# A change to a kernel

A Trainium2 kernel in raw Bass. Each change is traced through the code before it is run; then its result is given, and at the end why.

## The inputs

From the reference program:

~~~python
D_MODEL = 1024
BATCH = 1
SEQ = 256
DEPTH = 2
N_MEM = 256
XA_HEADS = 4
XA_HD = D_MODEL // XA_HEADS
W_A = D_MODEL
H_A = 8
HD_A = W_A // H_A
CONV_A = 4
C_RG = 8.0
W_B = D_MODEL // 2
POOL_WINDOWS = (2, 4, 8, 16)
G_B = len(POOL_WINDOWS)
HD_B = W_B // G_B
IN_AB = 2 * W_A + W_B
OUT_AB = W_A + W_B
CONV_C = 31
D_FF = 3 * D_MODEL
CONV_F = 3
EPS = 1e-6
N_EVEN = (DEPTH + 1) // 2
N_ODD = DEPTH // 2
DEPTH_2 = 1
HEAD_DIM = 64
BLOCK = 128
DIL_PATTERNS = ((128, 1), (512, 4), (2048, 16))
N_DIL_GROUPS = 3
DIL_HEADS_PER_GROUP = 8
DIL_HEADS = N_DIL_GROUPS * DIL_HEADS_PER_GROUP
DIL_WIDTH = DIL_HEADS * HEAD_DIM
DIL_MERGED = DIL_HEADS_PER_GROUP * HEAD_DIM
SWA_WINDOW = 128
SWA_Q_HEADS = 16
SWA_KV_HEADS = 2
SWA_Q_WIDTH = SWA_Q_HEADS * HEAD_DIM
SWA_KV_WIDTH = SWA_KV_HEADS * HEAD_DIM
IN_WIDTHS = (DIL_WIDTH, DIL_WIDTH, DIL_WIDTH, SWA_Q_WIDTH, SWA_KV_WIDTH, SWA_KV_WIDTH, D_MODEL, D_MODEL)
IN_WIDTH = sum(IN_WIDTHS)
MOE_GROUPS = 4
EXPERTS_PER_GROUP = 8
def setup_inputs(seed=0):
    out = dict(first_inputs(seed))
    for name, value in second_inputs(seed + 1).items():
        if name != "x":
            out[name + "_2"] = value
    return out
def setup_inputs(seed=0):
    import zlib
    import numpy as np
    out = dict(_drawn_inputs(seed))
    spreads = {}
    factors = {'a_gate_x_b': 8.0,
     'a_gate_a_b': 8.0,
     'c_norm': 8.501,
     'c_b_pw1': 14.597,
     'c_ln_b': 7.907,
     'c_b_pw2': 2.7,
     'xa_norm': 8.0,
     'xa_mem_norm': 6.512,
     'f_dw_b': 8.106,
     'b_group_2': 8.0,
     'b_router_2': 2.939,
     'c_dw_b': 8.0,
     'c_ln_g': 3.129}
    for name, (base, spread) in spreads.items():
        noise = np.random.default_rng([zlib.crc32(name.encode()), seed]).standard_normal(out[name].shape)
        drawn = base * np.exp(spread * noise) if base else spread * noise
        out[name] = __import__('jax').numpy.asarray(drawn.astype(out[name].dtype))
    for name, factor in factors.items():
        out[name] = (out[name] * factor).astype(out[name].dtype)
    return out
~~~

## The kernel

This version passes the check below. Parts that the changes do not touch are left out, as marked.

~~~python
from contextlib import ExitStack, contextmanager
import numpy as np
import concourse.bass as bass
from concourse import mybir
F32 = mybir.dt.float32
F32R = mybir.dt.float32r
ACT = mybir.ActivationFunctionType
ALU = mybir.AluOpType
AX = mybir.AxisListType
P = 128
T = 256
TT = T // P
D = 1024
KC = D // P
SLAB = 1024
EPS = 1e-6
NEG = -1e30
FF = 3 * D
FJ = FF // P
NE = 32
DE = 512
CAP = 64
# ... lines 23 to 29 stand in the diff
HALF = RAW // 2
SPLIT = 4
AHEAD = 3
# ... lines 33 to 39 stand in the diff
    S0[_name] = _n
    _n += _k
NSLAB = _n
COLS = [("ab_norm", 8), ("a_conv_w", 8 * CONV_A), ("a_conv_b", 8), ("a_gate_x_b", 8), ("a_gate_a_b", 8),
# ... lines 44 to 53 left out
USES, USE0 = [], {}
def _uses(name, who):
    USE0[name] = len(USES)
# ... lines 57 to 107 left out
    return sum(1 for w in USES[:u + 1] if w == who)
MM0 = {}
_n = 0
for _name, _k in (("x0", len(_attn_uses(XH))), ("x1", len(_attn_uses(XH))), ("attn2", sum(1 for _k in A2 if _k[0] != "fill"))):
# ... lines 112 to 118 stand in the diff
ACCS = {n: i for i, n in enumerate(["about", "wo0", "f0", "pw2", "wo1", "f1", "brd", "brs", "wout", "moe"])}
KB = 1024
MAP = [("raw", 48), ("wh", 16), ("wl", 16), ("x", 8), ("ah", 8), ("al", 8), ("mh", 8), ("ml", 8),
       ("yh", 12), ("yl", 12), ("arena", 46), ("konst", 6.5), ("cols", 3.25), ("tmp", 7), ("memr", 1)]
# ... lines 123 to 135 left out
SHORT0, SHORT1 = -(-S0["win"] // RAW) * RAW, S0["moe"] // RAW * RAW
def slot_of(s):
    return s % (HALF if SHORT0 <= s < SHORT1 else RAW)
def fills_of(s):
    if s < SHORT0:
        return s // RAW + 1
    if s < SHORT1:
        return SHORT0 // RAW + (s - SHORT0) // HALF + 1
    return s // RAW + 1 + ((SHORT1 - SHORT0) // HALF - (SHORT1 - SHORT0) // RAW if s % RAW < HALF
                           else -((SHORT1 - SHORT0) // RAW))
def back_to_same(s):
# ... lines 147 to 152 stand in the diff
    def __add__(self, k):
        return At(self.base + k, self.step, self.i)
    def of(self, f):
        a = f(self.base)
        if self.i is None:
            return a
        return self.i * (f(self.base + self.step) - a) + a
class Program:
    def __init__(self, eng, chain):
        self.eng, self.chain, self.count, self.last, self.before = eng, chain, {}, None, []
    def done(self, ins, sem=None):
        sem = self.chain if sem is None else sem
        if self.last is not None:
            self.before = self.before[-1:] + [(self.last, self.count[self.last.name])]
        ins.then_inc(sem, 1)
        base, k = self.count.get(sem.name, (None, 0))
        self.count[sem.name] = (base, k + 1)
        self.last = sem
    def fence(self, back=0):
        if self.last is not None:
            sem, (base, k) = self.before[-back] if back else (self.last, self.count[self.last.name])
            self.eng.wait_ge(sem, k if base is None else base + k)
# ... lines 175 to 177 left out
        before = {s.name: self.count.get(s.name, (None, 0))[1] for s in raised}
# ... lines 179 to 187 left out
        self.last = last
def program(nc, stream, cols_in, konst_in, masks_in, x_in, mem_in, router_in, out):
    ctx = ExitStack()
    with ctx:
        first_free = (nc.sbuf_base + 63) // 64 * 64
        def sb(name, where, at_kb, shape, dt=F32):
            return nc.alloc_sbuf_tensor_at(name, shape, dt, offset=first_free + OFF[where] + int(at_kb * KB))
        sems = {}
        def S(name):
            if name not in sems:
                sems[name] = ctx.enter_context(nc.semaphore(name))
            return sems[name]
        raw = sb("raw", "raw", 0, [P, RAW, SLAB])
# ... lines 201 to 205 left out
        mh = sb("mh", "mh", 0, [P, KC, T], F32R)
        ml = sb("ml", "ml", 0, [P, KC, T], F32R)
        yh = sb("yh", "yh", 0, [P, 12, T], F32R)
        yl = sb("yl", "yl", 0, [P, 12, T], F32R)
        mem = sb("mem_t", "yh", 4, [P, KC, T])
# ... lines 211 to 215 left out
        sq = sb("sq", "arena", 0, [P, KC, T])
        k_t = sb("k_t", "arena", 8, [P, KC, T])
        v_m = sb("v_m", "arena", 16, [P, TT, D])
        z = sb("z", "arena", 24, [P, 20, T])
        xr = sb("xr", "ah", 0, [P, KC, T])
        a_t = sb("a_t", "al", 0, [P, KC, T])
# ... lines 222 to 228 stand in the diff
        uf = sb("uf", "arena", 29, [P, 2, T])
        hid = sb("hid", "arena", 31, [P, 2, T])
        q2 = sb("q2", "arena", 0, [P, 20, T])
        k2 = sb("k2", "arena", 20, [P, 13, T])
# ... lines 233 to 250 left out
        zeros = sb("zeros", "arena", 45, [P, T], F32R)
# ... lines 252 to 263 left out
        ones = sb("ones", "tmp", 0, [P, P])
# ... lines 265 to 268 left out
        ms, rcol, mhalf = sm[:, 0:2], sm[:, 2:4], sm[:, 4:6]
# ... lines 270 to 274 left out
        pw = [ctx.enter_context(nc.psum_tensor(f"pw{n}", [P, 512], F32)) for n in range(4)]
        acc = [ctx.enter_context(nc.psum_tensor(f"acc{n}", [P, 512], F32)) for n in range(4)]
        def acc_of(n):
            return acc[n // 2][:, (n % 2) * T:(n % 2) * T + T]
        def col(name, n=0, step=0, i=None):
            if i is None:
                return cols[:, C0[name] + n:C0[name] + n + 1]
            return cols[:, bass.ds(i * step + (C0[name] + n), 1)]
        raw_in = [S(f"raw_in{n}") for n in range(RAW)]
        w_hi, w_lo_v, w_lo_p = S("w_hi"), S("w_lo_vector"), S("w_lo_pool")
        slab_done, mm_done = S("slab_done"), S("products_done")
        empty_v, empty_a = S("bank_emptied_vector"), S("bank_emptied_scalar")
        acc_full, acc_out = S("sum_full"), S("sum_taken")
        sq_ready, stat_full, ms_ready = S("squares"), S("sums_full"), S("mean_square")
        rstd_ready, diag_ready, bc_full = S("rstd_column"), S("diagonal"), S("spread_full")
        rstd_b_ready = S("rstd_spread")
        pair_hi, pair_lo = S("a_hi"), S("a_lo")
# ... lines 292 to 300 stand in the diff
            eng.wait_ge(slab_done, s.of(lambda n: n + 1))
        def wait_emptied(eng, u):
            eng.wait_ge(empty_v if USES[u] == "v" else empty_a, emptied(u))
        def wait_acc(eng, phase, n):
            n |= 1
            if n < KC - 1:
                eng.wait_ge(acc_full, (KC - 1) * ACCS[phase] + n + 1)
            else:
                wait_slab(eng, At(S0[phase] + dict(PHASES)[phase] - 1))
        def wait_new_x(eng, phase, c):
# ... lines 311 to 318 stand in the diff
            return S0["moe"] + (24 * p - 8 if p else 0)
        def moe_schedule(prog, raised, last, period):
            period(0, None)
# ... lines 322 to 332 left out
        @block.sync
        def _(sp):
            def load(s, d=None):
# ... lines 336 to 342 stand in the diff
                if b == SHORT1 + HALF:
                    sp.wait_ge(S("attn2_hi"), len(HEADS2))
                src = stream[d.base] if d.i is None else \
                    stream[bass.ds(d.i * d.step + d.base, 1), :, :].rearrange("a p n -> (a p) n")
                sp.dma_start(raw[:, slot_of(b), :], src).then_inc(raw_in[slot_of(b)], 16)
# ... lines 348 to 356 stand in the diff
                for j in range(RAW):
                    load(At(SHORT0 + RAW + j, RAW, i))
            for s in range(SHORT1, S0["moe"]):
                load(At(s))
# ... lines 361 to 371 left out
            sp.wait_ge(S("overflow_known"), 1)
            over = sp.value_load(overflow[0:1, 0:1], min_val=0, max_val=1)
            with sp.If(over > 0):
                wait_slab(sp, At(NSLAB - 1))
                with sp.Fori(0, NE) as i:
                    sp.wait_ge(S("dense_down"), i + 1)
# ... lines 378 to 380 left out
            sp.wait_ge(S("x_final"), KC)
            sp.dma_start(out, x[:]).then_inc(S("out_done"), 16)
            sp.wait_ge(S("out_done"), 16)
        @block.scalar
# ... lines 385 to 394 stand in the diff
                for c in range(KC):
                    ready(c)
                    A.done(act.activation(sq[:, c, :], src[:, c, :], ACT.Square), sq_ready)
                    if gain is not None:
                        A.done(act.activation(ah[:, c, :], src[:, c, :], ACT.Copy, scale=col(gain, c)), pair_hi)
# ... lines 400 to 403 left out
            act.dma_start(mem[:], mem_in).then_inc(S("mem_in"), 16)
# ... lines 405 to 420 left out
            for n in range(20):
# ... lines 422 to 424 left out
                if 12 <= n:
                    wait_emptied(act, USE0["abin"] + 4 + n - 12)
# ... lines 427 to 435 left out
            for n in range(4):
                split(At(gate_slab(n) + AHEAD))
                for h in (2 * n, 2 * n + 1):
# ... lines 439 to 444 left out
                    A.done(act.activation(t[2 + h % 2][:], pw[u % 4][:, T:2 * T], ACT.Tanh, bias=hba[:, h:h + 1],
                                          scale=0.5), empty_a)
                    A.fence()
                    A.done(act.activation(a_t[:, h, :], t[2 + h % 2][:], ACT.Exp, bias=n4sp[:, h:h + 1],
                                          scale=n4sp[:, h:h + 1]))
                    A.done(act.activation(z[:, 8 + h, :], t[2 + h % 2][:], ACT.Tanh, bias=p4sp[:, h:h + 1],
                                          scale=p4sp[:, h:h + 1]), S("gates_through"))
# ... lines 452 to 465 left out
            def cross(l):
                name, n_u = f"x{l}", USE0[f"x{l}"]
                for h in range(XH + 1):
                    if h < XH:
                        for qt in range(TT):
                            r, b = 2 * h + qt, pw[(n_u + x_score(h) + qt) % 4]
                            act.wait_ge(S(name + "_max"), r + 1)
                            A.done(act.activation(prob[:, h % 2, qt, :], b[:, 0:T], ACT.Exp,
                                                  bias=nmax[:, qt:qt + 1], accum_out=den[:, qt:qt + 1]), empty_a)
# ... lines 475 to 486 left out
            def glu(name, J):
                base = S0[name]
                def step(j, i=None):
# ... lines 490 to 494 left out
                    act.wait_ge(S(name + "_conv"), (jj + 1).of(lambda n: n))
# ... lines 496 to 498 left out
                    act.wait_ge(S(name + "_hidden"), (jj + 1).of(lambda n: n))
# ... lines 500 to 513 left out
            squares(x, lambda c: wait_new_x(act, "about", c), "xa_norm0")
# ... lines 515 to 517 left out
            squares(x, lambda c: wait_new_x(act, "wo0", c), "f_norm0")
            act.dma_start(mem[:], mem_in).then_inc(S("mem_again"), 16)
            glu("f0", FJ)
            squares(x, lambda c: wait_new_x(act, "f0", c), "c_norm")
            def glu_tanh(c):
# ... lines 523 to 556 stand in the diff
            cross(1)
            row_splits("wo1")
            squares(x, lambda c: wait_new_x(act, "wo1", c), "f_norm1")
            glu("f1", FJ)
            squares(x, lambda c: wait_new_x(act, "f1", c))
            squares(x, lambda c: act.wait_ge(S("x_normed"), c + 1), "g_mix")
            for n in range(46):
                split(At(S0["win"] + n + AHEAD))
            for m in range(len(HEADS2) + 1):
# ... lines 566 to 574 left out
                if m < len(HEADS2):
                    kind, h = HEADS2[m]
                    for qt in range(TT):
# ... lines 578 to 581 left out
                        if kind == "s":
                            A.done(act.activation(esink[:, qt:qt + 1], col("sinks", h), ACT.Exp,
                                                  bias=nmax[:, qt:qt + 1]))
# ... lines 585 to 588 left out
                if 1 <= m <= 8:
                    for _, n in fill2(m - 1):
                        wait_emptied(act, USE0["attn2"] + A2["fill", n])
                        A.done(act.activation(gt[:, n - 46, :], gt[:, n - 46, :], ACT.Tanh, scale=0.5),
                               S("mix_gates"))
                if m >= 1:
                    kind, h = HEADS2[m - 1]
                    key = ("mix", m - 1)
                    c, half = mixed_at(kind, h)
# ... lines 598 to 609 left out
            for j in range(4):
                act.wait_ge(S("h_turned"), j + 1)
                A.done(act.activation(htok_hi[:, j // 2, 512 * (j % 2):512 * (j % 2) + 512], pw[j][:, :], ACT.Copy,
                                      scale=rcol[:, j // 2:j // 2 + 1]), S("h_turned_hi"))
# ... lines 614 to 633 left out
            def turned_out(p):
                act.wait_ge(S("hidden_turned"), (p + 1).of(lambda n: n))
                A.done(act.activation(ht[:], pw[2][:, :].rearrange("p (n s) -> p n s", n=4), ACT.Copy),
                       S("hidden_turned_out"))
            def back_out(p):
                act.wait_ge(S("slots_turned"), (p + 1).of(lambda n: n))
                A.done(act.activation(back[:, p.base % 2, :], pw[3][:, 0:T], ACT.Copy), S("slots_turned_out"))
            def period(p, i):
# ... lines 642 to 652 left out
                if p:
                    act.wait_ge(S("hidden_done"), pp.of(lambda n: n))
# ... lines 655 to 667 left out
            with act.If(over > 0):
                with act.Fori(0, NE) as i:
# ... lines 670 to 674 left out
                    for n in range(2):
                        act.activation(dense_turned[:, 2 * n:2 * n + 2, :],
                                       pw[n][:, :].rearrange("p (c t) -> p c t", c=2), ACT.Copy) \
                            .then_inc(S("dense_turned"), 1)
            squares(x, lambda c: wait_new_x(act, "moe", c))
        @block.gpsimd
# ... lines 681 to 689 stand in the diff
                for k in range(n):
                    split(At(s + k + AHEAD))
            def rstd(name, mean=False):
                pool.wait_ge(ms_ready, NORMS[name] + 1)
                G.fence()
                if mean:
                    G.done(pool.tensor_copy(rcol, ms), rstd_ready)
                else:
                    G.done(pool.tensor_tensor(rcol, ms, mhalf, ALU.pow), rstd_ready)
# ... lines 699 to 702 left out
            for n in range(20):
# ... lines 704 to 706 left out
                if n in (7, 10, 13, 16):
                    g = (n - 7) // 3
                    wait_emptied(pool, USE0["abin"] + g)
                    src = z[:, 16 + g, :]
                    for j in range(g + 1):
# ... lines 712 to 715 left out
                        src = dst
# ... lines 717 to 733 left out
            def glu(name, J):
                base = S0[name]
                def step(j, i=None):
# ... lines 737 to 743 left out
                    pool.wait_ge(S(name + "_hid_hi"), (jj + 1).of(lambda n: n))
# ... lines 745 to 755 left out
            glu("f0", FJ)
            pool.wait_ge(S("mem_again"), 16)
            pool.wait_ge(rstd_b_ready, NORMS["mem"] + 1)
            pool.wait_ge(acc_out, KC * ACCS["f0"] + 1)
# ... lines 760 to 780 stand in the diff
            rstd("f1")
            glu("f1", FJ)
            rstd("final")
            rstd("mix")
            splits(S0["win"], 62 + 20)
            rstd("moe")
            rstd("out")
        @block.vector
# ... lines 789 to 797 stand in the diff
                for k in range(n):
                    split(At(s + k + AHEAD))
            def norm_mean(name, eps=EPS):
                dve.wait_ge(stat_full, NORMS[name] + 1)
                V.fence()
                V.done(dve.tensor_scalar(ms, acc[0][:, 0:2], 1.0 / D, eps, ALU.mult, ALU.add), ms_ready)
            def norm_spread(name, dst):
                dve.wait_ge(rstd_ready, NORMS[name] + 1)
                V.fence()
                for q in range(TT):
                    V.done(dve.tensor_scalar(diag[:, q, :], ident[:], rcol[:, q:q + 1], None, ALU.mult), diag_ready)
                dve.wait_ge(bc_full, spread_no(name))
                V.fence()
                V.done(dve.tensor_copy(dst, acc[0][:, T:2 * T]), rstd_b_ready)
                V.fence()
            def pair_lo_parts(pair, gain):
                for c in range(KC):
                    dve.wait_ge(pair_hi, KC * PAIRS[pair] + c + 1)
                    V.done(dve.scalar_tensor_tensor(al[:, c, :], x[:, c, :], col(gain, c),
                                                    ah[:, c, :].bitcast(F32), ALU.mult, ALU.subtract), pair_lo)
            def take_sums(phase, bias=None):
                for c in range(KC):
# ... lines 820 to 823 left out
                    if bias is None:
                        ins = dve.tensor_tensor(x[:, c, :], acc_of(c), x[:, c, :], ALU.add)
                    else:
                        ins = dve.scalar_tensor_tensor(x[:, c, :], acc_of(c), col(bias, c), x[:, c, :],
                                                       ALU.add, ALU.add)
                    V.done(ins, acc_out)
            def col_out(name, n, dst, scale=None, by=None, slab=None):
# ... lines 831 to 833 left out
                if by is None:
                    ins = dve.tensor_copy(dst, b)
                elif scale is None:
                    ins = dve.tensor_tensor(dst, b, by, ALU.mult)
                else:
                    ins = dve.scalar_tensor_tensor(dst, b, scale, by, ALU.mult, ALU.mult)
                V.done(ins, empty_v)
            dve.memset(ones[:], 1.0).then_inc(S("ones"), 1)
# ... lines 842 to 945 left out
            def values_out(name, half):
                wait_slab(dve, At(S0[name] + 4 * half + 3))
                for q in range(TT):
                    u = USE0[name] + 2 * half + q
                    V.done(dve.tensor_copy(v_m[:, q, half * 512:half * 512 + 512], pw[u % 4][:, :]), empty_v)
# ... lines 951 to 999 left out
            def glu(name, J):
# ... lines 1001 to 1033 left out
                def up(j, jj, s, u):
                    wait_slab(dve, s)
                    if j >= 2:
                        dve.wait_ge(S(name + "_hid_lo"), (jj + -1).of(lambda n: n))
# ... lines 1038 to 1040 left out
                    dve.wait_ge(S(name + "_act"), (jj + 1).of(lambda n: n))
# ... lines 1042 to 1060 left out
            take_sums("wo0")
            normed_pair("f0", "f0", "f_norm0")
            glu("f0", FJ)
            take_sums("f0")
# ... lines 1065 to 1086 stand in the diff
                    for k in ([0, 1, 2] if n == 2 else [n] if n < 16 else []):
                        c, ta, tb = k // 2, t[2 * (k // 2 % 2)][:], t[2 * (k // 2 % 2) + 1][:]
                        V.fence()
                        col_out("pw1", k, tb if k % 2 else ta, by=rstd_b[:])
                        if k % 2:
                            dve.wait_ge(S("glu_tanh"), c + 1)
                            V.done(dve.tensor_scalar(tb, tb, 0.5, 0.5, ALU.mult, ALU.add))
                            V.fence()
                            V.done(dve.scalar_tensor_tensor(hpad[:, c, CONV_C - 1:], ta, col("c_b_pw1", c), tb,
                                                            ALU.add, ALU.mult), S("glu_out"))
# ... lines 1097 to 1124 stand in the diff
            queries(1)
            cross(1)
            splits(S0["wo1"], 8)
            take_sums("wo1")
# ... lines 1129 to 1178 left out
            for m in range(len(HEADS2) + 1):
# ... lines 1180 to 1218 left out
                if m >= 1:
                    kind, h = HEADS2[m - 1]
                    u = USE0["attn2"] + A2["mix", m - 1]
                    c, half = mixed_at(kind, h)
# ... lines 1223 to 1322 left out
            def period(p, i):
# ... lines 1324 to 1335 left out
                if p:
                    dve.wait_ge(S("hidden_turned"), pp.of(lambda n: n))
                dve.wait_ge(S("slot_gates"), (pp + 1).of(lambda n: 2 * n))
# ... lines 1339 to 1370 left out
        def _(pe):
# ... lines 1372 to 1376 left out
            def norm_sums(name, src, ready):
                for c in range(KC):
                    ready(min(c + 1, KC - 1) if c == 0 else c)
                    for q in range(TT):
                        last = pe.matmul(acc[0][:, q:q + 1], src[:, c, q * P:q * P + P], ones[:, 0:1],
# ... lines 1382 to 1389 stand in the diff
                    last = pe.matmul(acc[0][:, T + q * P:T + q * P + P], ones[:], diag[:, q, :], start=True, stop=True)
                last.then_inc(bc_full, 1)
            def drain(u):
                for who, sem in (("v", empty_v), ("a", empty_a)):
                    if u and emptied(u - 1, who):
                        pe.wait_ge(sem, emptied(u - 1, who))
            def col_slab(s, u, hi, lo, wait_n=None, first_ready=None):
# ... lines 1397 to 1403 left out
                last.then_inc(slab_done, 1)
            def col_phase(name, n, hi, lo, ready=None, hook=None, straight=None, s_off=0, u_off=0):
                s0, u0 = S0[name] + s_off, USE0[name] + u_off
                straight = straight or (8 if n == 8 else 4)
                v0 = emptied(u0 - 1, "v") if u0 else 0
                drain(u0)
# ... lines 1410 to 1417 left out
            def row_slab(s, k, first, last):
                wait_split(pe, s)
                for n in range(KC):
                    ins = tile3(acc_of(n), s, n, yh[:, k, :], yl[:, k, :], first and n % 2 == 0, last,
                                skip_group_check=True)
                    if last and n < KC - 1:
                        ins.then_inc(acc_full, 1)
                ins.then_inc(slab_done, 1)
            def row_phase(name, order, ready, norm):
                if ACCS[name]:
                    pe.wait_ge(acc_out, KC * ACCS[name])
                if norm is not None:
                    pe.wait_ge(rstd_b_ready, NORMS[norm] + 1)
                for n, k in enumerate(order):
                    ready(k)
                    row_slab(At(S0[name] + n), k, n == 0, n == len(order) - 1)
            def pair_ready(pair):
                return lambda k: pe.wait_ge(pair_lo, KC * PAIRS[pair] + k + 1)
            def value_slab(s, kk, banks, hi, lo):
                wait_split(pe, s)
                slot = s.base % SPLIT
                for e in range(2):
                    k, w = 2 * kk + e, slice(e * 512, e * 512 + 512)
                    for q in range(TT):
                        dst, tk = banks[q][:, :], slice(q * P, q * P + P)
                        pe.matmul(dst, hi[:, k, tk], wh[:, slot, w], start=(k == 0), stop=False)
# ... lines 1444 to 1454 stand in the diff
                for h in range(XH + 1):
                    if h < XH:
                        for qt in range(TT):
# ... lines 1458 to 1484 left out
            def glu(name, J, pair, hook=None):
                base, u0 = S0[name], USE0[name]
                v0 = emptied(u0 - 1, "v")
                drain(u0)
                def bank_free(j, jj, kind):
                    if j < 2:
                        return
                    pe.wait_ge(empty_v, (jj + -2).of(lambda n: v0 + 2 * n + (1 if kind == "g" else 2)))
                def row(j, jj, s, last=False):
                    pe.wait_ge(S(name + "_hid_lo"), (jj + 1).of(lambda n: n))
# ... lines 1495 to 1528 left out
            def sq_sums_mem():
                pe.wait_ge(rstd_b_ready, NORMS["ab"] + 1)
                sq_sums("mem")
            col_phase("abin", 20, ah, al, pair_ready("abin"), abin_hook, straight=8)
            col_phase("k0", 8, mh, ml, lambda k: pe.wait_ge(S("m_lo"), k + 1))
            for n in range(4):
# ... lines 1535 to 1547 left out
                tile3(pw[u % 4][:, 0:T], s, 4, yh[:, 8 + n, :], yl[:, 8 + n, :], True, True) \
                    .then_inc(slab_done, 1)
                if n == 0:
                    pe.wait_ge(rstd_b_ready, NORMS["mem"] + 1)
                half = n // 2
# ... lines 1553 to 1555 left out
            row_phase("about", [8, 9, 10, 11, 0, 1, 2, 3, 4, 5, 6, 7],
                      lambda k: pe.wait_ge(S("yb_lo"), k - 7) if k >= 8 else pe.wait_ge(S("ya_lo"), k + 1), "mem")
            def spread_hook(name):
                return lambda k=1: norm_spread(name) if k == 1 else None
            def cross_layer(l):
# ... lines 1561 to 1563 left out
                row_phase(f"wo{l}", range(8),
                          lambda k: wait_emptied(pe, USE0[f"x{l}"] + x_turn(k // 2) + 2), f"xa{l}")
                sq_sums(f"f{l}")
                glu(f"f{l}", FJ, f"f{l}", lambda: norm_spread(f"f{l}"))
            cross_layer(0)
# ... lines 1569 to 1584 stand in the diff
            sq_sums("mix")
            col_phase("win", 32, ah, al, pair_ready("win"), spread_hook("mix"))
            for b in range(3):
# ... lines 1588 to 1601 left out
            last.then_inc(slab_done, 1)
# ... lines 1603 to 1611 left out
            def branch_slab(phase, n):
                if n == 0:
                    pe.wait_ge(acc_out, KC * ACCS[phase])
                    if phase == "brd":
                        pe.wait_ge(rstd_b_ready, NORMS["mix"] + 1)
                wait_emptied(pe, n_u + A2["mix", 2 * n + 1 + (8 if phase == "brs" else 0)])
                row_slab(At(S0[phase] + n), n + (4 if phase == "brs" else 0), n == 0,
                         n == dict(PHASES)[phase] - 1)
            for m in range(len(HEADS2) + 1):
                if m < len(HEADS2):
                    kind, h = HEADS2[m]
                    for qt in range(TT):
                        nk = P * (qt + 1)
                        for g in range(groups(kind)):
                            u = n_u + A2["score", m, qt, g]
                            qc, kc, half = heads_at(kind, h, g)
                            wait_emptied(pe, u - 4)
                            pe.matmul(pw[u % 4][:, 0:nk], q2[half:half + 64, qc, qt * P:qt * P + P],
                                      k2[half:half + 64, kc, 0:nk], start=True, stop=True).then_inc(mm_done, 1)
# ... lines 1631 to 1644 left out
                if m >= 1:
# ... lines 1646 to 1648 left out
                    c, half = mixed_at(kind, h)
                    for g in range(G_):
                        va = 512 * g + 64 * h if kind == "d" else 1536 + 64 * (h // 8)
                        dst = pw[u % 4][half:half + 64, :]
                        pe.matmul(dst[:, 0:T], v2[:, 0, va:va + 64], pt2[:, g, 0:T], start=(g == 0), stop=False,
                                  skip_group_check=True)
# ... lines 1655 to 1833 left out
def _channels(v):
    return np.asarray(v).reshape(-1, P).T
def _col_slabs(w):
    k, n = w.shape
    return w.reshape(k // P, P, n // P, P).transpose(2, 1, 0, 3).reshape(n // P, P, SLAB)
def _row_slabs(w):
    return w.reshape(-1, P, SLAB)
def _value_slabs(w):
    return w.reshape(4, 2, P, -1, 512).transpose(3, 0, 2, 1, 4).reshape(-1, P, SLAB)
def _glu_slabs(g, u, d, J):
    out = np.empty((3 * J, P, SLAB), np.float32)
    for j in range(J):
        out[glu_slab(0, J, "g", j)] = g[j]
# ... lines 1847 to 1852 stand in the diff
def _layout(i):
    a = {k: np.asarray(v) for k, v in i.items()}
    w_in = a["ab_w_in"][0]
# ... lines 1856 to 1863 left out
    pw1 = _col_slabs(a["c_w_pw1"][0])
    pw1 = np.stack([pw1[:8], pw1[8:]], 1).reshape(16, P, SLAB)
# ... lines 1866 to 1873 left out
    def ffn(l):
        up = _col_slabs(a["f_w_up"][l])
        return _glu_slabs(up[:FJ], up[FJ:], _row_slabs(a["f_w_down"][l]), FJ)
    both = np.concatenate([a["w_e_gate_2"][0], a["w_e_up_2"][0]], 2).reshape(NE, KC, P, SLAB)
# ... lines 1878 to 1884 stand in the diff
    assert stream.shape == (NSLAB, P, SLAB), stream.shape
    rows = np.broadcast_to
    cols = {"ab_norm": _channels(a["ab_norm"][0]), "a_conv_w": _taps(a["a_conv_w"][0]),
            "a_conv_b": _channels(a["a_conv_b"][0]), "a_gate_x_b": _channels(a["a_gate_x_b"][0]),
# ... lines 1889 to 1896 stand in the diff
            "sinks": rows(a["sinks_2"][0], (P, 16)),
            "r_bias": rows(np.concatenate([a["b_group_2"][0], a["b_router_2"][0]]), (P, 36))}
    for l in range(2):
# ... lines 1900 to 1935 left out
~~~

## The check

Each version is built for the chip and then run in the instruction-level simulator with its race detector on. The run must end, and the outputs must be finite and agree with the reference within bounds. A version can fail by a data race, a semaphore race, a deadlock, NaN or inf, wrong values, a read of memory that it has not written, or a refusal by the build. The simulator fills memory that was never written with NaN and refuses most reads of bytes that still belong to an earlier tile.

## Change 1, to the kernel above

~~~diff
--- before.py
+++ after.py
@@ -23,7 +23,8 @@
 PAIRS_E = NE // 2
 EXPERT = 12
 CONV_A, CONV_C, CONV_F = 4, 31, 3
-POOL_CONV = 2
+CONV_TAPS = 8
+CW = 4 * KC // 2
 XH = 4
 POOLS = (2, 4, 8, 16)
 RAW = 12
@@ -33,7 +34,7 @@
 SLOPES_DIL = [2.0 ** (-8.0 * (h + 1) / 24) for h in range(24)]
 SLOPES_SWA = [2.0 ** (-8.0 * (h + 1) / 16) for h in range(16)]
 PHASES = [("abin", 20), ("k0", 8), ("gv", 12), ("about", 12), ("q0", 8), ("wo0", 8),
-          ("f0", 3 * FJ), ("pw1", 16), ("k1", 8), ("v1", 8), ("pw2", 8), ("q1", 8), ("wo1", 8),
+          ("f0", 3 * FJ), ("pw1", 16), ("k1", 8), ("cw", CW), ("v1", 8), ("pw2", 8), ("q1", 8), ("wo1", 8),
           ("f1", 3 * FJ), ("win", 62), ("brd", 4), ("brs", 8), ("wout", 8), ("moe", EXPERT * NE)]
 S0, _n = {}, 0
 for _name, _k in PHASES:
@@ -112,7 +113,7 @@
     MM0[_name] = _n
     _n += _k
 NORMS = {n: i for i, n in enumerate(
-    ["ab", "mem", "xa0", "f0", "c", "lnmean", "ln", "xa1", "f1", "final", "mix", "moe", "out"])}
+    ["ab", "mem", "xa0", "f0", "c", "xa1", "f1", "final", "mix", "moe", "out"])}
 def spread_no(name):
     return NORMS[name] + (name != "out")
 PAIRS = {n: i for i, n in enumerate(["abin", "q0", "f0", "pw1", "q1", "f1", "win", "moe"])}
@@ -147,6 +148,10 @@
     if SHORT0 + HALF <= s < SHORT1 + HALF:
         return HALF
     return SHORT1 - SHORT0 + RAW if SHORT1 + HALF <= s < SHORT1 + RAW else RAW
+def is_conv(s):
+    return S0["cw"] <= s < S0["cw"] + CW
+def split_no(s):
+    return s if s < S0["cw"] else s - CW
 class At:
     def __init__(self, base, step=0, i=None):
         self.base, self.step, self.i = base, step, i
@@ -222,7 +227,6 @@
         pt = sb("pt", "arena", 24, [P, 2, TT, T])
         prob = sb("prob", "arena", 28, [P, 2, TT, T])
         hpad = sb("hpad", "arena", 24, [P, KC, T + CONV_C - 1])
-        tap = sb("tap_products", "arena", 42, [P, 4, T])
         cv = sb("cv", "arena", 34, [P, KC, T])
         gpad = sb("gpad", "arena", 24, [P, 2, T + 2])
         cf = sb("cf", "arena", 27, [P, 2, T])
@@ -292,9 +296,9 @@
         block = ctx.enter_context(nc.Block())
         def wait_split(eng, s):
             if s.base % 2 == 0:
-                eng.wait_ge(w_lo_v, s.of(lambda n: n // 2 + 1))
+                eng.wait_ge(w_lo_v, s.of(lambda n: split_no(n) // 2 + 1))
             else:
-                eng.wait_ge(w_lo_p, s.of(lambda n: (n + 1) // 2))
+                eng.wait_ge(w_lo_p, s.of(lambda n: (split_no(n) + 1) // 2))
         def wait_raw(eng, s):
             eng.wait_ge(raw_in[slot_of(s.base)], s.of(lambda n: 16 * fills_of(n)))
         def wait_slab(eng, s):
@@ -311,8 +315,8 @@
             eng.wait_ge(acc_out, KC * ACCS[phase] + c + 1)
         def gather_bank(j):
             return j if j < 4 else 3 - j % 2
-        def taps_until(n):
-            return POOL_CONV * CONV_C * max(n - 4, 0) // 27
+        def conv_acc(c):
+            return (acc[1], acc[2], acc[3], pw[(USE0["v1"] + 3) % 4])[c % 4]
         def expert_at(n):
             return n % 2, n // 2
         def gu_slab(p):
@@ -336,7 +340,7 @@
                 b, d = s.base, d or s
                 if b >= RAW:
                     was = s + -back_to_same(b)
-                    if was.base < S0["moe"]:
+                    if was.base < S0["moe"] and not is_conv(was.base):
                         wait_split(sp, was)
                     else:
                         wait_slab(sp, was)
@@ -348,9 +352,15 @@
             sp.dma_start(x[:], x_in).then_inc(S("x_in"), 16)
             for s in range(2 * RAW):
                 load(At(s))
-            with sp.Fori(0, SHORT0 // RAW - 2) as i:
+            early, late = S0["cw"] // RAW - 1, -(-(S0["cw"] + CW) // RAW) + 1
+            with sp.Fori(0, early) as i:
                 for j in range(RAW):
                     load(At(2 * RAW + j, RAW, i))
+            for s in range((early + 2) * RAW, late * RAW):
+                load(At(s))
+            with sp.Fori(0, SHORT0 // RAW - late) as i:
+                for j in range(RAW):
+                    load(At(late * RAW + j, RAW, i))
             for s in range(SHORT0, SHORT0 + RAW):
                 load(At(s))
             with sp.Fori(0, (SHORT1 - SHORT0) // RAW - 1) as i:
@@ -385,10 +395,12 @@
         def _(act):
             A = Program(act, S("scalar_chain"))
             def split(s):
-                if s.base >= S0["moe"]:
+                if s.base >= S0["moe"] or is_conv(s.base):
                     return
                 wait_raw(act, s)
-                if s.base >= SPLIT:
+                if S0["v1"] <= s.base < S0["v1"] + SPLIT:
+                    wait_slab(act, s + -(SPLIT + CW))
+                elif s.base >= SPLIT:
                     wait_slab(act, s + -SPLIT)
                 A.done(act.activation(wh[:, s.base % SPLIT, :], raw[:, slot_of(s.base), :], ACT.Copy), w_hi)
             def squares(src, ready, gain=None, name=None):
@@ -523,34 +535,36 @@
                 wait_emptied(act, USE0["pw1"] + 2 * c + 1)
                 tb = t[2 * (c % 2) + 1][:]
                 A.done(act.activation(tb, tb, ACT.Tanh, bias=hbc[:, c:c + 1], scale=0.5), S("glu_tanh"))
-            done_taps = 0
-            for n in range(32):
+            for n in range(24):
                 split(At(S0["pw1"] + n + AHEAD))
                 if n % 2 == 0 and 2 <= n <= 16:
                     glu_tanh(n // 2 - 1)
                 if n == 10:
                     mem_pair(1)
-                if n == 5:
-                    act.wait_ge(S("glu_out"), POOL_CONV)
-                upto = taps_until(n)
-                for m in range(done_taps, upto):
-                    c, k = m % POOL_CONV, m // POOL_CONV
-                    w, src = col("c_dw_w", c * CONV_C + k), hpad[:, c, k:k + T]
-                    if m - 4 >= POOL_CONV:
-                        act.wait_ge(S("tap_added"), m - 4 - POOL_CONV + 1)
-                    if k == 0:
-                        A.done(act.activation(cv[:, c, :], src, ACT.Identity, scale=w, bias=col("c_dw_b", c)),
-                               S("tap_product"))
-                    else:
-                        A.done(act.activation(tap[:, m % 4, :], src, ACT.Copy, scale=w), S("tap_product"))
-                done_taps = upto
-            squares(cv, lambda c: act.wait_ge(S("ln_centred"), c + 1))
+            for c in range(KC):
+                wait_slab(act, At(S0["cw"] + 4 * (c // 2) + 3))
+                A.done(act.activation(cv[:, c, :], conv_acc(c)[:, 0:T], ACT.Identity, bias=col("c_dw_b", c)),
+                       S("conv_out"))
+                if c == KC - 5:
+                    split(At(S0["v1"]))
+                    split(At(S0["v1"] + 1))
+                if c == KC - 3:
+                    split(At(S0["v1"] + 2))
+                    split(At(S0["v1"] + 3))
+            split(At(S0["v1"] + 4))
+            for c in range(KC):
+                act.wait_ge(S("ln_centred"), c + 1)
+                A.done(act.activation(sq[:, c, :], cv[:, c, :], ACT.Square), S("ln_square"))
+            split(At(S0["v1"] + 5))
+            split(At(S0["v1"] + 6))
             for c in range(KC):
                 act.wait_ge(S("ln_scaled"), c + 1)
                 A.done(act.activation(cv[:, c, :], cv[:, c, :], ACT.Silu, bias=col("c_ln_b", c),
                                       scale=col("c_ln_g", c)), S("ln_silu"))
                 A.fence()
                 A.done(act.activation(yh[:, c, :], cv[:, c, :], ACT.Copy), S("ln_hi"))
+                if c % 2 == 1:
+                    split(At(S0["v1"] + 7 + c // 2))
             row_splits("pw2")
             squares(x, lambda c: wait_new_x(act, "pw2", c), "xa_norm1")
             row_splits("q1")
@@ -681,9 +695,9 @@
         def _(pool):
             G = Program(pool, S("pool_chain"))
             def split(s):
-                if s.base >= S0["moe"] or s.base % 2 == 0:
+                if s.base >= S0["moe"] or is_conv(s.base) or s.base % 2 == 0:
                     return
-                pool.wait_ge(w_hi, s.of(lambda n: n + 1))
+                pool.wait_ge(w_hi, s.of(lambda n: split_no(n) + 1))
                 G.done(pool.tensor_tensor(wl[:, s.base % SPLIT, :], raw[:, slot_of(s.base), :],
                                           wh[:, s.base % SPLIT, :].bitcast(F32), ALU.subtract), w_lo_p)
             def splits(s, n):
@@ -760,21 +774,17 @@
             def mem_again(c):
                 G.done(pool.tensor_tensor(mem[:, c, :], mem[:, c, :], mem_rstd[:], ALU.mult), S("mem_normed_again"))
             rstd("c")
-            done_taps = 0
-            for n in range(32):
+            for n in range(24):
                 split(At(S0["pw1"] + n + AHEAD))
                 if n < 4:
                     mem_again(2 * n)
                     mem_again(2 * n + 1)
-                upto = taps_until(n)
-                for m in range(max(done_taps, POOL_CONV), upto):
-                    c = m % POOL_CONV
-                    pool.wait_ge(S("tap_product"), m + 1)
-                    G.fence(POOL_CONV - 1)
-                    G.done(pool.tensor_tensor(cv[:, c, :], cv[:, c, :], tap[:, m % 4, :], ALU.add), S("tap_added"))
-                done_taps = upto
-            rstd("lnmean", mean=True)
-            rstd("ln")
+            for n in range(6):
+                split(At(S0["v1"] + n))
+            pool.wait_ge(S("ln_var"), 1)
+            G.done(pool.tensor_tensor(t[1][:], t[0][:], mhalf[:, 0:1].broadcast_to([P, T]), ALU.pow), S("ln_rstd"))
+            for n in range(6, 8 + AHEAD):
+                split(At(S0["v1"] + n))
             splits(S0["pw2"], 8)
             rstd("xa1")
             splits(S0["q1"], 16)
@@ -789,9 +799,9 @@
         def _(dve):
             V = Program(dve, S("vector_chain"))
             def split(s):
-                if s.base >= S0["moe"] or s.base % 2 == 1:
+                if s.base >= S0["moe"] or is_conv(s.base) or s.base % 2 == 1:
                     return
-                dve.wait_ge(w_hi, s.of(lambda n: n + 1))
+                dve.wait_ge(w_hi, s.of(lambda n: split_no(n) + 1))
                 V.done(dve.tensor_tensor(wl[:, s.base % SPLIT, :], raw[:, slot_of(s.base), :],
                                          wh[:, s.base % SPLIT, :].bitcast(F32), ALU.subtract), w_lo_v)
             def splits(s, n):
@@ -1065,22 +1075,8 @@
             normed_pair("c", "pw1", "c_norm")
             V.fence()
             V.done(dve.memset(hpad[:, :, 0:CONV_C - 1], 0.0), S("conv_padding"))
-            groups_c = [(2, 3), (4, 5), (6, 7)]
-            taps = [(c, k, len(g)) for g in groups_c for k in range(CONV_C) for c in g]
-            def conv_taps(lo, hi):
-                for c, k, size in taps[lo:hi]:
-                    w = col("c_dw_w", c * CONV_C + k)
-                    src = hpad[:, c, k:k + T]
-                    V.fence(size - 1)
-                    if k == 0:
-                        V.done(dve.tensor_scalar(cv[:, c, :], src, w, col("c_dw_b", c), ALU.mult, ALU.add))
-                    else:
-                        V.done(dve.scalar_tensor_tensor(cv[:, c, :], src, w, cv[:, c, :], ALU.mult, ALU.add),
-                               S("conv_out") if k == CONV_C - 1 else None)
-            done_taps = 0
-            for n in range(32):
-                s = S0["pw1"] + n
-                split(At(s + AHEAD))
+            for n in range(24):
+                split(At(S0["pw1"] + n + AHEAD))
                 if n == 2:
                     norm_spread("c", rstd_b[:])
                 if 2 <= n < 18:
@@ -1097,28 +1093,31 @@
                 if 11 <= n < 15:
                     mem_lo(1, 2 * (n - 11))
                     mem_lo(1, 2 * (n - 11) + 1)
-                if 16 <= n < 24:
+                if n >= 16:
                     col_out("k1", n - 16, k_t[:, n - 16, :])
-                if n in (27, 31):
-                    values_out("v1", (n - 27) // 4)
-                upto = min(len(taps) * max(n - 6, 0) // 25, 2 * CONV_C * max((min(n, 15) + 1) // 4 - 1, 0))
-                conv_taps(done_taps, upto)
-                done_taps = upto
-            conv_taps(done_taps, len(taps))
-            norm_mean("lnmean", 0.0)
-            norm_spread("lnmean", t[0][:])
-            V.fence()
+            split(At(S0["v1"]))
+            split(At(S0["v1"] + 2))
+            dve.wait_ge(S("ln_mean"), 1)
             for c in range(KC):
-                V.done(dve.tensor_tensor(cv[:, c, :], cv[:, c, :], t[0][:], ALU.subtract), S("ln_centred"))
-            norm_mean("ln")
-            norm_spread("ln", t[0][:])
-            V.fence()
+                V.done(dve.scalar_tensor_tensor(cv[:, c, :], acc[0][:, 0:T], -1.0 / D, cv[:, c, :],
+                                                ALU.mult, ALU.add), S("ln_centred"))
+            split(At(S0["v1"] + 4))
+            dve.wait_ge(S("ln_square_sum"), 1)
+            V.done(dve.tensor_scalar(t[0][:], acc[1][:, 0:T], 1.0 / D, EPS, ALU.mult, ALU.add), S("ln_var"))
+            dve.wait_ge(S("ln_rstd"), 1)
             for c in range(KC):
-                V.done(dve.tensor_tensor(cv[:, c, :], cv[:, c, :], t[0][:], ALU.mult), S("ln_scaled"))
+                V.done(dve.tensor_tensor(cv[:, c, :], cv[:, c, :], t[1][:], ALU.mult), S("ln_scaled"))
+                if c == 1:
+                    values_out("v1", 0)
+                if c == 3:
+                    split(At(S0["v1"] + 6))
             for c in range(KC):
                 dve.wait_ge(S("ln_hi"), c + 1)
                 V.done(dve.tensor_tensor(yl[:, c, :], cv[:, c, :], yh[:, c, :].bitcast(F32), ALU.subtract),
                        S("ln_lo"))
+                if c % 2 == 1:
+                    split(At(S0["v1"] + 7 + c // 2))
+            values_out("v1", 1)
             splits(S0["pw2"], 8)
             take_sums("pw2", "c_b_pw2")
             normed_pair("xa1", "q1", "xa_norm1")
@@ -1382,8 +1381,7 @@
                                          start=(c == 0 and q == 0), stop=(c == KC - 1), skip_group_check=True)
                 last.then_inc(stat_full, 1)
             def sq_sums(name):
-                norm_sums(name, sq, lambda c: pe.wait_ge(sq_ready, KC * (NORMS[name] - (NORMS[name] > NORMS["lnmean"]))
-                                                         + c + 1))
+                norm_sums(name, sq, lambda c: pe.wait_ge(sq_ready, KC * NORMS[name] + c + 1))
             def norm_spread(name):
                 pe.wait_ge(diag_ready, TT * spread_no(name))
                 for q in range(TT):
@@ -1444,11 +1442,55 @@
                         pe.matmul(dst, hi[:, k, tk], wl[:, slot, w], start=False, stop=False)
                         last = pe.matmul(dst, lo[:, k, tk], wh[:, slot, w], start=False, stop=(k == KC - 1))
                 last.then_inc(slab_done, 1)
-            def values(s0, u0, hi, lo, half):
+            def values(s0, u0, hi, lo, half, hook=None):
                 for q in range(TT):
                     wait_emptied(pe, u0 + 2 * half + q - 4)
                 for kk in range(4):
                     value_slab(At(s0 + 4 * half + kk), kk, [pw[(u0 + 2 * half + q) % 4] for q in range(TT)], hi, lo)
+                    if hook:
+                        hook(kk)
+            def conv(hook):
+                drain(USE0["v1"])
+                pe.wait_ge(acc_out, KC * ACCS["pw2"])
+                pe.wait_ge(rstd_b_ready, NORMS["c"] + 1)
+                for n in range(CW):
+                    s, pair = At(S0["cw"] + n), n // 4
+                    if n % 4 == 0:
+                        pe.wait_ge(S("conv_padding"), 1)
+                        pe.wait_ge(S("glu_out"), 2 * pair + 2)
+                        if n >= 8:
+                            pe.wait_ge(S("conv_out"), 2 * (n // 4) - 2)
+                    wait_raw(pe, s)
+                    for j in range(min(CONV_TAPS, CONV_C - CONV_TAPS * (n % 4))):
+                        k = CONV_TAPS * (n % 4) + j
+                        for c in (2 * pair, 2 * pair + 1):
+                            for half in range(2):
+                                src = slice(64 * half, 64 * half + 64)
+                                to = 64 * (half ^ c % 2)
+                                w = 2 * j * 64 + 64 * (c % 2)
+                                ins = pe.matmul(conv_acc(c)[to:to + 64, 0:T], raw[src, slot_of(s.base), w:w + 64],
+                                                hpad[src, c, k:k + T], start=(k == 0), stop=(k == CONV_C - 1),
+                                                skip_group_check=True)
+                    ins.then_inc(slab_done, 1)
+                    hook(n)
+            def ln_mean(c):
+                pe.wait_ge(S("conv_out"), c + 1)
+                last = pe.matmul(acc[0][:, 0:T], ones[:], cv[:, c, :], start=(c == 0), stop=(c == KC - 1))
+                if c == KC - 1:
+                    last.then_inc(S("ln_mean"), 1)
+            def mean_hook(n):
+                if n % 4 == 0 and n:
+                    ln_mean(n // 2 - 2)
+                    ln_mean(n // 2 - 1)
+            def ln_hook(kk):
+                if kk == 0:
+                    ln_mean(KC - 2)
+                    ln_mean(KC - 1)
+                if kk == 2:
+                    for c in range(KC):
+                        pe.wait_ge(S("ln_square"), c + 1)
+                        last = pe.matmul(acc[1][:, 0:T], ones[:], sq[:, c, :], start=(c == 0), stop=(c == KC - 1))
+                    last.then_inc(S("ln_square_sum"), 1)
             def cross(l):
                 name, n_u = f"x{l}", USE0[f"x{l}"]
                 wait_emptied(pe, n_u - 1)
@@ -1569,16 +1611,11 @@
             sq_sums("c")
             col_phase("pw1", 16, ah, al, pair_ready("pw1"), spread_hook("c"))
             col_phase("k1", 8, mh, ml, lambda k: pe.wait_ge(S("m_lo"), KC + k + 1))
-            for half in range(2):
-                values(S0["v1"], USE0["v1"], mh, ml, half)
-            pe.wait_ge(rstd_b_ready, NORMS["c"] + 1)
-            norm_sums("lnmean", cv, lambda c: pe.wait_ge(
-                *((S("tap_added"), POOL_CONV * (CONV_C - 2) + c + 1) if c < POOL_CONV else
-                  (S("conv_out"), c + 1 - POOL_CONV))))
-            norm_spread("lnmean")
-            sq_sums("ln")
-            norm_spread("ln")
-            row_phase("pw2", range(8), lambda k: pe.wait_ge(S("ln_lo"), k + 1), "ln")
+            conv(mean_hook)
+            values(S0["v1"], USE0["v1"], mh, ml, 0, ln_hook)
+            values(S0["v1"], USE0["v1"], mh, ml, 1)
+            pe.wait_ge(S("ln_var"), 1)
+            row_phase("pw2", range(8), lambda k: pe.wait_ge(S("ln_lo"), k + 1), "c")
             cross_layer(1)
             sq_sums("final")
             norm_spread("final")
@@ -1847,6 +1884,20 @@
         out[glu_slab(0, J, "u", j)] = u[j]
         out[glu_slab(0, J, "d", j)] = d[j]
     return out
+def _swapped(v):
+    v = v.copy()
+    for c in range(1, KC, 2):
+        v[c * P:c * P + P] = np.concatenate([v[c * P + 64:c * P + P], v[c * P:c * P + 64]])
+    return v
+def _conv_slabs(w):
+    out = np.zeros((CW, P, 2 * CONV_TAPS, 64), np.float32)
+    p = np.arange(P)
+    for n in range(CW):
+        for j in range(min(CONV_TAPS, CONV_C - CONV_TAPS * (n % 4))):
+            for e in range(2):
+                c = 2 * (n // 4) + e
+                out[n, p, 2 * j + e, p % 64] = w[CONV_TAPS * (n % 4) + j, c * P:c * P + P]
+    return out.reshape(CW, P, SLAB)
 def _taps(w):
     k = w.shape[0]
     return w.reshape(k, -1, P).transpose(2, 1, 0).reshape(P, -1)
@@ -1878,7 +1929,7 @@
     experts = np.concatenate([both, a["w_e_down_2"][0].reshape(NE, DE // P, P, SLAB)], 1).reshape(-1, P, SLAB)
     parts = [_col_slabs(np.concatenate([w_in[:, 2 * D:], w_in[:, :2 * D]], 1)), _col_slabs(a["xa_wk"][0]), gates_values, about,
              _col_slabs(a["xa_wq"][0]), _row_slabs(a["xa_wo"][0]), ffn(0), pw1, _col_slabs(a["xa_wk"][1]),
-             _value_slabs(a["xa_wv"][1]), _row_slabs(a["c_w_pw2"][0]), _col_slabs(a["xa_wq"][1]),
+             _conv_slabs(a["c_dw_w"][0]), _value_slabs(a["xa_wv"][1]), _row_slabs(_swapped(a["c_w_pw2"][0])), _col_slabs(a["xa_wq"][1]),
              _row_slabs(a["xa_wo"][1]), ffn(1), *win, _row_slabs(a["w_br_dil_2"][0]), _row_slabs(br_swa),
              _row_slabs(a["w_out_2"][0]), experts]
     stream = np.concatenate(parts)
@@ -1889,8 +1940,8 @@
             "a_gate_a_b": _channels(a["a_gate_a_b"][0]), "a_lambda": _channels(a["a_lambda"][0]),
             "b_group_b": _channels(a["b_group_b"][0]), "b_scale": _channels(a["b_scale"][0]),
             "c_norm": _channels(a["c_norm"][0]), "c_b_pw1": _channels(a["c_b_pw1"][0]),
-            "c_dw_w": _taps(a["c_dw_w"][0]), "c_dw_b": _channels(a["c_dw_b"][0]),
-            "c_ln_g": _channels(a["c_ln_g"][0]), "c_ln_b": _channels(a["c_ln_b"][0]),
+            "c_dw_w": _taps(a["c_dw_w"][0]), "c_dw_b": _channels(_swapped(a["c_dw_b"][0])),
+            "c_ln_g": _channels(_swapped(a["c_ln_g"][0])), "c_ln_b": _channels(_swapped(a["c_ln_b"][0])),
             "c_b_pw2": _channels(a["c_b_pw2"][0]),
             "final_norm": _channels(a["final_norm"]), "g_mix": _channels(a["g_mix_2"][0]),
             "g_ffn": _channels(a["g_ffn_2"][0]), "g_final": _channels(a["g_final_2"]),
~~~

### Trace

1. Hunks in diff order.
   - Constants: `POOL_CONV` goes; `CONV_TAPS = 8` and `CW = 16` come.
   - `PHASES` gains `("cw", 16)` between k1 and v1.
   - `NORMS` loses lnmean and ln.
   - `is_conv` and `split_no` are new; the `tap` buffer goes.
   - `wait_split` uses `split_no`; `conv_acc` names acc1, acc2, acc3 and a pw bank.
   - Sync: conv slots are freed on `slab_done`, and the load loops are cut differently.
   - Scalar: split guard, `conv_out`, `ln_square`, SiLU and v1 splits.
   - Pool: tap adds go, `ln_rstd` into t[1] comes.
   - Vector: taps go; centring reads acc[0], variance reads acc[1].
   - PE: `sq_sums` count, `conv`, `ln_mean`, hooks, pw2 norm "c".
   - Host: `_conv_slabs`, `_swapped`.

2. Slab numbers: pw1 140, k1 156, cw 164..179, v1 180, pw2 188, q1 196, wo1 204, f1 212, win 284, brd 346, brs 350, wout 358, moe 366. SHORT0 = 288, SHORT1 = 360. Does the load sequence miss a slab? `early` = 12 and `late` = 16. Loads are 0..23, then 24..167, then static 168..191, then 8 trips for 192..287. No gap.
   `is_conv(was.base)` is evaluated once per loop body. The early loop's `was` reaches only 155 and the late loop's starts at 180, so every conv `was` (164..179) falls in the static loads 176..191. Closed.

3. Does the shift break slots near moe? Slab 366 is now both moe's first slab and `SHORT1 + HALF`. `back_to_same` gives 84, so `was` = 282, slot 6 for both. `fills_of(366)` = 31 - 6 = 25 and `fills_of(282)` = 24. Slab 360 gives 31 + 6 = 37 after 354's 24 + 11 + 1 = 36. Slabs 372..377 go back 12 to 360..365; slab 378 goes back to 366. The first twelve moe slabs thus have a non-moe predecessor, as 350..361 did with moe at 350. The moe load lines are left out.

4. Split counters. An even slab waits `split_no(n) // 2 + 1`. For 180 that is 83, and the even slabs 0..162 plus 180 are 83. For 181 it is (165 + 1) // 2 = 83, and the odd slabs to 163 plus 181 are 83. `w_hi` for 180 is 165. CW is 16, so parity and `% SPLIT` hold. Slot reuse: 180 waits slab 160 through `s + -(SPLIT + CW)`, the earlier user of wh slot 0; 184 waits 180. Closed.

5. Norm counts. `sq_ready` is now `KC * NORMS[name]`. The ln squares raise `ln_square` instead, so xa1 (5) waits 40 + c + 1 after five earlier rounds. The stat, mean-square, rstd and spread counts all lose the same two rounds. `row_phase` for pw2 with "c" waits 5, which is met. Closed.

6. Conv banks. `drain(USE0["v1"])` and `acc_out >= 24` free pw and acc before the first write. Pair 0 uses acc1 and acc2, pair 1 acc3 and pw[u0+3]. At n=8, `conv_out >= 2`, so channel chunks 0 and 1 have been read; at n=12 the wait is 4. Scalar reads chunk c only after slab 4*(c//2)+3. Values half 0 writes pw[u0] and pw[u0+1]; half 1 writes pw[u0+3], and `ln_mean(7)` in the kk=0 hook has already waited `conv_out` 8. No same-bank engine overlap.

7. Conv arithmetic. `half ^ c % 2` parses as `half ^ (c % 2)`. For even c the halves stay; for odd c, source 0..63 lands at 64..127. `_swapped` swaps exactly odd chunks in the conv bias, ln gain, ln bias and pw2's rows, while `c_b_pw2` stays. The weight column `2*j*64 + 64*(c%2)` equals index (2j+e)*64 of `_conv_slabs`. The last slab has 31 - 24 = 7 taps, ending at k=30 with `stop`. `start` at k=0 clears one bank for the two quadrants written, and the other half clears the other two; the Trainium skill's PSUM page gives this quadrant-wise zero region. Correct sum.

8. Can two row tiles collide in one bank? For even c, rows 0..63 write partitions 0..63 and rows 64..127 write 64..127 of the same bank. Each bank × quadrant receives one row tile only for a given c, and chunk c+4 comes after `conv_out`. The Trainium skill's PSUM page quotes the vendor as forbidding different row tiles in one bank at once, while its measured collision is within one bank × quadrant. The latter does not occur here; the vendor wording leaves a residual risk.

9. Operands are fp32 in SBUF, both starting at 0 or 64, with output in PSUM at 0 or 64 and N=256. That is legal. The raw slab is waited by `wait_raw`, hpad by `conv_padding` and `glu_out >= 2*pair+2`. The slot is refilled only after `slab_done`.

10. Does the LN chain stall? The first v1 trips:
   - Scalar splits 180 and 181 after chunk 3. Load 180 waits conv slab 168, already done. It splits 182 and 183 after chunk 5, with load 183 waiting 171.
   - Scalar's split 184 waits slab 180, which PE raises before its hook waits `conv_out` 8.
   - Vector: splits 180 and 182, then `ln_mean`, eight centrings, split 184 (`w_hi` 169).
   - PE runs 181 and 182, then waits `ln_square` 8. Scalar needs only `ln_centred`, so this is met.
   - Pool splits through 185, whose `w_hi` 170 comes from Scalar after the squares and slab 181. Then `ln_var`, `ln_rstd`.
   - Vector at c=1 waits slab 183; PE's needs are 183's pool split, done.
   - Scalar at c=1 splits 187 (slab 183), at c=3 188 (slab 184), at c=5 189 (185), at c=7 190 (slab 186). Slab 186 needs Vector's split at c=3, whose `w_hi` 171 Scalar raised before the SiLU loop.
   - Vector's 188 and 190 follow `ln_hi`; Pool's 187 and 189 follow `ln_rstd`.
   
   No cycle.

11. Memory order. acc[0] is centred from after `ln_mean`; pw2 rewrites it after `ln_var` and `ln_lo`. The centring reads are ordered through `ln_centred`, `ln_square` and PE's wait. acc[1] is rewritten for the square sum after chunk 4 was read, and pw2 waits `ln_var`. Scaling overwrites cv after `ln_square_sum`, hence after Scalar's squares. t[1]'s last GLU read (chunk 6) precedes `glu_out`, then conv, `ln_mean`, `ln_var`, so Pool may write it. hpad ends at 24 KB + 9152 B, below cv at 34 KB. yh overlaps mem, but `mem_lo` finished before k1's products. SiLU and the high copy have a fence between them.

12. Same-engine reads: `ln_scaled` follows its own centring writes with cross-engine waits between, and `yl` follows `ln_hi`. The mean is -sum/1024 added, variance plus EPS, power by `mhalf` (its fill is left out, but `rstd` uses it as the exponent).

13. No fault is found. The riskiest new access is the 64×64 matmuls in two row tiles of one bank; `to = 64 * (half ^ c % 2)` keeps each quadrant to a single row tile. The next risk, a stall in the v1 splits, closes at `s + -(SPLIT + CW)` and Vector's `split` at c=3. The forecast is a pass.

Verdict before the run: it passes the check (chance of passing: 80 in 100).

### Result

The version passed the check. It also gave the right result on a Trainium2 chip.

## Why change 1 passed

A near version deadlocked:

~~~text
DeadlockException: Deadlock detected!
simulate(): machine quiescent with 27 timeline(s) still parked — deadlock:
  core 0 I-10096: parked on SemWait { wait: SyncWait { sync_type: semaphore, id: 117, ant_name: Some("bank_emptied_vector"), wait_mode: sem_ge_imm, wait_value: Some(116), wait_reg: None }, receive_overhead_ns: 12 }
  core 0 I-1793: parked on SemWait { wait: SyncWait { sync_type: semaphore, id: 100, ant_name: Some("raw_in0"), wait_mode: sem_ge_imm, wait_value: Some(256), wait_reg: None }, receive_overhead_ns: 4 }
[cut]
~~~

From that version to this one (the hunks that bear on the fault; 2 others are left out):

~~~diff
--- before.py
+++ after.py
@@ -153,6 +153,4 @@
 def split_no(s):
     return s if s < S0["cw"] else s - CW
-def ahead(s):
-    return s + AHEAD if s + AHEAD < S0["cw"] else s + AHEAD + CW
 class At:
     def __init__(self, base, step=0, i=None):
@@ -398,5 +396,5 @@
             A = Program(act, S("scalar_chain"))
             def split(s):
-                if s.base >= S0["moe"]:
+                if s.base >= S0["moe"] or is_conv(s.base):
                     return
                 wait_raw(act, s)
@@ -539,14 +537,19 @@
                 A.done(act.activation(tb, tb, ACT.Tanh, bias=hbc[:, c:c + 1], scale=0.5), S("glu_tanh"))
             for n in range(24):
-                split(At(ahead(S0["pw1"] + n)))
+                split(At(S0["pw1"] + n + AHEAD))
                 if n % 2 == 0 and 2 <= n <= 16:
                     glu_tanh(n // 2 - 1)
                 if n == 10:
                     mem_pair(1)
-            split(At(S0["v1"] + 3))
             for c in range(KC):
                 wait_slab(act, At(S0["cw"] + 4 * (c // 2) + 3))
                 A.done(act.activation(cv[:, c, :], conv_acc(c)[:, 0:T], ACT.Identity, bias=col("c_dw_b", c)),
                        S("conv_out"))
+                if c == KC - 5:
+                    split(At(S0["v1"]))
+                    split(At(S0["v1"] + 1))
+                if c == KC - 3:
+                    split(At(S0["v1"] + 2))
+                    split(At(S0["v1"] + 3))
             split(At(S0["v1"] + 4))
             for c in range(KC):
@@ -797,5 +800,5 @@
             V = Program(dve, S("vector_chain"))
             def split(s):
-                if s.base >= S0["moe"] or s.base % 2 == 1:
+                if s.base >= S0["moe"] or is_conv(s.base) or s.base % 2 == 1:
                     return
                 dve.wait_ge(w_hi, s.of(lambda n: split_no(n) + 1))
@@ -1074,5 +1077,5 @@
             V.done(dve.memset(hpad[:, :, 0:CONV_C - 1], 0.0), S("conv_padding"))
             for n in range(24):
-                split(At(ahead(S0["pw1"] + n)))
+                split(At(S0["pw1"] + n + AHEAD))
                 if n == 2:
                     norm_spread("c", rstd_b[:])
@@ -1093,4 +1096,6 @@
                 if n >= 16:
                     col_out("k1", n - 16, k_t[:, n - 16, :])
+            split(At(S0["v1"]))
+            split(At(S0["v1"] + 2))
             dve.wait_ge(S("ln_mean"), 1)
             for c in range(KC):
~~~

The easiest break is the ring refill across the conv slabs. Slab 180 uses slot 0, last held by conv slab 168. The sync engine loads it only after `wait_slab(sp, was)`, so PE must first finish 168, and `conv` begins with `drain(USE0["v1"])`, which needs Vector's k1 copies.

The near version's `ahead` maps 164 to 180 at n = 21. Scalar's `split` then runs `wait_raw` on slot 0 for fill 180 // 12 + 1 = 16, or 16 * 16 = 256: exactly the parked `raw_in0` wait of 256. Vector's `split(At(ahead(S0["pw1"] + n)))` at n = 21 waits for that high half before `col_out("k1", 5, ...)`. PE lacks this copy; the parked `bank_emptied_vector` wait of 116 is likely PE's, though the left-out counts prevent recounting it. The cycle is Scalar, sync, PE, Vector, Scalar.

The passing version returns on `is_conv(s.base)` inside the loop. Scalar splits 180 under `if c == KC - 5`, after chunk 3 has waited for slab 171, so 168 is done. Vector splits 180 after all k1 copies. The deciding rule, that an engine's stream stops at an unmet wait, comes from the code and the message.

The trace in hindsight. The forecast was right. Step 10 decided it: "Load 180 waits conv slab 168, already done" is the dependency that the near version breaks. It did not mention that Vector's k1 copies must precede that split, and step 13 names the wh-slot wait and the c=3 split as the closing lines for a stall, while the near message concerns the raw-slot refill. Step 3 touched left-out moe loads, and step 12 the left-out fill of `mhalf`. The chip's right result supports step 8's reading for this pattern: two row tiles in one bank but different quadrants. It does not prove the vendor's wider wording unnecessary.

To carry over. When slabs that skip the split stage are put into a shared load ring, check for each split moved past them that its slot's previous slab can finish without any drain copy that stands later on the waiting engines.
